# A change to a kernel

A Trainium2 kernel in Tile for eight cores. Each change is traced through the code before it is run; then its result is given, and at the end why.

## The inputs

From the reference program:

~~~python
D_MODEL = 2048
BATCH = 1
SEQ = 256
DEPTH = 1
MIX_WIDTH = D_MODEL
CONV_WIDTH = MIX_WIDTH // 2
CONV_GROUPS = 8
CONV_K = 3
ATTN_WIDTH = MIX_WIDTH - CONV_WIDTH
N_DIFF_HEADS = 8
DIFF_DK = ATTN_WIDTH // N_DIFF_HEADS // 2
DIFF_DV = 2 * DIFF_DK
FFN_DIM = 5632
Q_BLOCK = 128
EPS = 1e-6
IN_COLS = 3 * CONV_WIDTH + 3 * ATTN_WIDTH
kernel_name = "hybrid_conv_diffattn_macaron_block"
_drawn_inputs = setup_float32
def setup_float32(seed: int = 0) -> dict:
    key = jax.random.key(0)
    ks = jax.random.split(key, 20)
    f32 = jnp.float32
    def w(k, shape, fan_in):
        return jax.random.normal(k, shape, f32) * fan_in ** -0.5
    def gain(k, shape):
        return 1.0 + 0.05 * jax.random.normal(k, shape, f32)
    return {
        "x": jax.random.normal(ks[0], (BATCH, SEQ, D_MODEL), f32),
        "ffn1_norm": gain(ks[1], (DEPTH, D_MODEL)),
        "ffn1_w_gate": w(ks[2], (DEPTH, D_MODEL, FFN_DIM), D_MODEL),
        "ffn1_w_up": w(ks[3], (DEPTH, D_MODEL, FFN_DIM), D_MODEL),
        "ffn1_w_down": w(ks[4], (DEPTH, FFN_DIM, D_MODEL), FFN_DIM),
        "mix_norm": gain(ks[5], (DEPTH, D_MODEL)),
        "w_in": w(ks[6], (DEPTH, D_MODEL, IN_COLS), D_MODEL),
        "conv_w": w(ks[7], (DEPTH, CONV_K, CONV_WIDTH), CONV_K),
        "lambda_q1": 0.1 * jax.random.normal(ks[8], (DEPTH, DIFF_DK), f32),
        "lambda_k1": 0.1 * jax.random.normal(ks[9], (DEPTH, DIFF_DK), f32),
        "lambda_q2": 0.1 * jax.random.normal(ks[10], (DEPTH, DIFF_DK), f32),
        "lambda_k2": 0.1 * jax.random.normal(ks[11], (DEPTH, DIFF_DK), f32),
        "subln_w": gain(ks[12], (DEPTH, DIFF_DV)),
        "w_out": w(ks[13], (DEPTH, MIX_WIDTH, D_MODEL), MIX_WIDTH),
        "ffn2_norm": gain(ks[14], (DEPTH, D_MODEL)),
        "ffn2_w_gate": w(ks[15], (DEPTH, D_MODEL, FFN_DIM), D_MODEL),
        "ffn2_w_up": w(ks[16], (DEPTH, D_MODEL, FFN_DIM), D_MODEL),
        "ffn2_w_down": w(ks[17], (DEPTH, FFN_DIM, D_MODEL), FFN_DIM),
        "final_norm": gain(ks[18], (D_MODEL,)),
    }
def setup_float32(seed=0):
    import zlib
    import numpy as np
    out = dict(_drawn_inputs(seed))
    spreads = {}
    factors = {'lambda_k1': 8.0, 'lambda_q2': 8.0, 'subln_w': 2.925, 'ffn2_norm': 3.661}
    for name, (base, spread) in spreads.items():
        noise = np.random.default_rng([zlib.crc32(name.encode()), seed]).standard_normal(out[name].shape)
        drawn = base * np.exp(spread * noise) if base else spread * noise
        out[name] = __import__('jax').numpy.asarray(drawn.astype(out[name].dtype))
    for name, factor in factors.items():
        out[name] = (out[name] * factor).astype(out[name].dtype)
    return out
def setup_inputs():
    return {k: jnp.asarray(v).astype(jnp.bfloat16) for k, v in setup_float32(0).items()}
~~~

## The kernel

This version passes the check below. Lines that stand in the diff are not repeated here, as marked.

~~~python
import math
import numpy as np
from concourse import mybir
import concourse.bass as bass
ALL = [list(range(8))]
A8 = ("core_a", "core_b", "hbm")
F32 = mybir.dt.float32
BF = mybir.dt.bfloat16
# ... lines 9 to 14 stand in the diff
FF = 704
SQD = math.sqrt(2048.0)
def input_shard_spec():
    return {
        "ffn1_w_gate": (None, None, A8),
        "ffn1_w_up": (None, None, A8),
        "ffn1_w_down": (None, A8, None),
        "w_in": (None, None, "core_a"),
        "w_out": (None, A8, None),
        "ffn2_w_gate": (None, None, A8),
        "ffn2_w_up": (None, None, A8),
        "ffn2_w_down": (None, A8, None),
    }
def _const_tables():
    t = np.zeros((128, 272), np.float32)
    t[:, 0:128] = np.eye(128)
    for p in range(128):
        t[p, 128 + p % 16] = 1.0
    q = np.arange(128)[:, None]
    k = np.arange(128)[None, :]
    t[:, 144:272] = np.where(k <= q, 0.0, -1e30)
    m = np.zeros((8, 128, 2), np.float32)
# ... lines 37 to 197 stand in the diff
                        o, l = (b0, b1)[gu_][:, i * 128:i * 128 + 128], wk[:, gu_, i * 128:i * 128 + 128]
# ... lines 199 to 253 stand in the diff
                    V.tensor_copy(y[:], b[:, 0:256])
                else:
# ... lines 256 to 278 stand in the diff
                        if hf == 0:
                            V.tensor_copy(ot[:, 0:1024], pb[0:16, :])
                        else:
# ... lines 282 to 378 stand in the diff
                for i in range(2):
# ... lines 380 to 400 stand in the diff
~~~

## The check

Each version is built for the chip and then run in the instruction-level simulator with its race detector on. The run must end, and the outputs must be finite and agree with the reference within bounds. A version can fail by a data race, a semaphore race, a deadlock, NaN or inf, wrong values, a read of memory that it has not written, or a refusal by the build. The simulator fills memory that was never written with NaN and refuses most reads of bytes that still belong to an earlier tile. Tile gives a tile its slot at its first write; tiles of one tag take their slots in the order in which the code first writes them, while other ready work may be reordered; a deadlock over slots is found when the kernel is built.

## Change 1, to the kernel above

~~~diff
--- before.py
+++ after.py
@@ -9,6 +9,7 @@
 ACTF = mybir.ActivationFunctionType
 ALU = mybir.AluOpType
 AX = mybir.AxisListType
+ENG = mybir.EngineType
 EPS = 1e-6
 D = 2048
 NK = 16
@@ -37,161 +38,232 @@
     m[:4, :, 0] = 1.0
     m[4:, :, 1] = 1.0
     return t, m
+class Event:
+    def __init__(self):
+        self.time = None
+class Emitter:
+    def __init__(self):
+        self.t = 0.0
+        self.procs = []
+        self.n = 0
+    def spawn(self, gen, prio):
+        self.n += 1
+        self.procs.append([prio, self.n, self.t, gen])
+    def run(self):
+        while self.procs:
+            def wake(p):
+                if isinstance(p[2], Event):
+                    return None if p[2].time is None else p[2].time
+                return p[2]
+            known = [(wake(p), p) for p in self.procs if wake(p) is not None]
+            ready = [p for w, p in known if w <= self.t + 1e-9]
+            if not ready:
+                self.t = min(w for w, _ in known)
+                continue
+            p = min(ready, key=lambda p: (p[0], p[1]))
+            try:
+                v = next(p[3])
+            except StopIteration:
+                self.procs.remove(p)
+                continue
+            p[2] = v if isinstance(v, Event) else self.t + v
 def kernel(tc, ins, outs):
     nc = tc.nc
     out = outs[0]
     V, S, G, T = nc.vector, nc.scalar, nc.gpsimd, nc.tensor
+    em = Emitter()
     tab_np, msk_np = _const_tables()
     tab_d = nc.inline_tensor(tab_np, name="ctab")
     msk_d = nc.inline_tensor(msk_np, name="cmsk")
     pid_s = nc.sync.partition_id()
     pid_g = nc.gpsimd.partition_id()
+    def sync_after(later, earlier):
+        tc.add_manual_dep(later.ins, earlier.ins.name,
+                          mybir.DependencyInfo(mybir.DependencyClass.Sync, mybir.DependencyReason.DATA),
+                          reason="dma pacing")
     with (
         tc.sbuf_pool(name="wp", bufs=1) as wp,
         tc.sbuf_pool(name="cp", bufs=1) as cp,
         tc.sbuf_pool(name="ap", bufs=1) as ap,
         tc.sbuf_pool(name="sp", bufs=2) as sp,
-        tc.psum_pool(name="pp", bufs=8) as pp,
+        tc.psum_pool(name="pp", bufs=3) as pp,
+        tc.manual_schedule(engines={ENG.PE, ENG.Activation, ENG.DVE, ENG.Pool, ENG.SP}),
     ):
-        def bank(name):
-            return pp.tile([128, 512], F32, tag="bank", name=name)
-        def bank_bf(name):
-            return pp.tile([128, 1024], BF, tag="bank", name=name)
+        def bank(h, name):
+            return pp.tile([128, 512], F32, tag=f"g{h}", name=name)
+        def bank_bf(h, name):
+            return pp.tile([128, 1024], BF, tag=f"g{h}", name=name)
+        def obank(name):
+            return pp.tile([128, 512], F32, tag="o", name=name, bufs=2)
+        def mm(o, lhsT, rhs, n, start, stop):
+            T.matmul(o, lhsT=lhsT, rhs=rhs, start=start, stop=stop, skip_group_check=True)
+            em.t += max(n, 50) / 1950.0
+        def tr(o, in_, idn):
+            T.transpose(o, in_, idn)
+            em.t += 128 / 1950.0
+        S.preload_act_table(ACTF.Ln)
         x_sb = [cp.tile([128, D], BF, name=f"x{h}") for h in range(2)]
         xin = ins["x"]
-        nc.sync.dma_start(out=x_sb[0][:], in_=xin[0, 0:128, :])
+        for c in range(2):
+            nc.sync.dma_start(out=x_sb[0][:, 1024 * c:1024 * c + 1024], in_=xin[0, 0:128, 1024 * c:1024 * c + 1024])
+        vec1 = cp.tile([16, 128], BF, name="vec1")
         vecs = cp.tile([128, 128], BF, name="vecs")
         V.memset(vecs[:], 0.0)
-        for i, n in enumerate(["ffn1_norm", "mix_norm", "ffn2_norm"]):
-            nc.scalar.dma_start(out=vecs[16 * i:16 * i + 16, :], in_=ins[n][0].rearrange("(a b) -> a b", b=128))
-        nc.scalar.dma_start(out=vecs[48:64, :], in_=ins["final_norm"][:].rearrange("(a b) -> a b", b=128))
-        nc.scalar.dma_start(out=vecs[64:65, :], in_=ins["subln_w"][:, :])
         tab = cp.tile([128, 272], BF, name="tab")
         nc.gpsimd.dma_start(out=tab[:], in_=tab_d[:, :])
+        nc.gpsimd.dma_start(out=vec1[:], in_=ins["ffn1_norm"][0].rearrange("(a b) -> a b", b=128))
         ident = tab[:, 0:128]
         sel1 = tab[:, 128:144]
         cmask = tab[:, 144:272]
-        selown = cp.tile([128, 16], BF, name="selown")
-        nc.gpsimd.dma_start(out=selown[:], in_=tab_d[:, bass.ds(pid_g * 16, 16)])
-        msk = cp.tile([128, 2], F32, name="msk")
-        nc.gpsimd.dma_start(out=msk[:], in_=msk_d[bass.ds(pid_g, 1), :, :].rearrange("a p c -> (a p) c"))
-        for k in range(3):
-            nc.gpsimd.dma_start(out=vecs[96 + 2 * k:98 + 2 * k, :],
-                                in_=ins["conv_w"][0, k, bass.ds((pid_g % 4) * 256, 256)].rearrange("(i b) -> i b", b=128))
-        lamv = cp.tile([128, 4, 64], BF, name="lamv")
-        for i, n in enumerate(["lambda_q1", "lambda_k1", "lambda_q2", "lambda_k2"]):
-            nc.scalar.dma_start(out=lamv[:, i, :], in_=ins[n][:, :].to_broadcast([128, 64]))
-        def load_gu(f):
+        pace = []
+        arrive = {}
+        clock = [2.2]
+        def wload(out_ap, in_ap, nbytes, key=None, depth=3):
+            d = nc.sync.dma_start(out=out_ap, in_=in_ap)
+            if len(pace) >= depth + 6:
+                sync_after(d, pace[-depth])
+            pace.append(d)
+            clock[0] += nbytes / 330e3
+            if key is not None:
+                arrive[key] = clock[0] + 1.0
+            return d
+        def load_gu(f, first=False):
             wg = ins[f + "_w_gate"][0].rearrange("(k p) c -> p k c", p=128)
             wu = ins[f + "_w_up"][0].rearrange("(k p) c -> p k c", p=128)
             tiles = []
             for i in range(8):
                 w = wp.tile([128, 2, 2, FF], BF, tag=f"gu{i}", name=f"gu{i}_{f}")
-                nc.sync.dma_start(out=w[:, :, 0, :], in_=wg[:, 2 * i:2 * i + 2, :])
-                nc.sync.dma_start(out=w[:, :, 1, :], in_=wu[:, 2 * i:2 * i + 2, :])
+                wload(w[:, :, 0, :], wg[:, 2 * i:2 * i + 2, :], 128 * 2 * FF * 2)
+                wload(w[:, :, 1, :], wu[:, 2 * i:2 * i + 2, :], 128 * 2 * FF * 2, (f, "gu", i))
                 tiles.append(w)
-                if i == 0 and f == "ffn1":
+                if i == 0 and first:
                     nc.sync.dma_start(out=x_sb[1][:], in_=xin[0, 128:256, :])
+                    clock[0] += 1.6
             return tiles
         def load_down(f):
             wd = ins[f + "_w_down"][0]
             tiles = []
             for k in range(5):
                 w = wp.tile([128, D], BF, tag=f"wd{k}", name=f"wd{k}_{f}")
-                nc.sync.dma_start(out=w[:], in_=wd[128 * k:128 * k + 128, :])
+                wload(w[:], wd[128 * k:128 * k + 128, :], 128 * D * 2, (f, "wd", k))
                 tiles.append(w)
             w = wp.tile([128, D], BF, tag="wd5", name=f"wd5_{f}")
-            G.memset(w[64:128, :], 0.0)
-            nc.sync.dma_start(out=w[0:64, :], in_=wd[640:704, :])
+            wload(w[0:64, :], wd[640:704, :], 64 * D * 2, (f, "wd", 5))
             tiles.append(w)
             return tiles
-        gu1 = load_gu("ffn1")
+        clock[0] += 1.6
+        gu1 = load_gu("ffn1", True)
+        for i, n in enumerate(["mix_norm", "ffn2_norm"]):
+            nc.gpsimd.dma_start(out=vecs[16 * i:16 * i + 16, :], in_=ins[n][0].rearrange("(a b) -> a b", b=128))
+        nc.gpsimd.dma_start(out=vecs[32:48, :], in_=ins["final_norm"][:].rearrange("(a b) -> a b", b=128))
+        nc.gpsimd.dma_start(out=vecs[64:65, :], in_=ins["subln_w"][:, :])
+        for k in range(3):
+            nc.gpsimd.dma_start(out=vecs[96 + 2 * k:98 + 2 * k, :],
+                                in_=ins["conv_w"][0, k, bass.ds((pid_g % 4) * 256, 256)].rearrange("(i b) -> i b", b=128))
+        selown = cp.tile([128, 16], BF, name="selown")
+        nc.gpsimd.dma_start(out=selown[:], in_=tab_d[:, bass.ds(pid_g * 16, 16)])
+        msk = cp.tile([128, 2], F32, name="msk")
+        nc.gpsimd.dma_start(out=msk[:], in_=msk_d[bass.ds(pid_g, 1), :, :].rearrange("a p c -> (a p) c"))
+        lamv = cp.tile([128, 4, 64], BF, name="lamv")
+        for i, n in enumerate(["lambda_q1", "lambda_k1", "lambda_q2", "lambda_k2"]):
+            nc.gpsimd.dma_start(out=lamv[:, i, :], in_=ins[n][:, :].to_broadcast([128, 64]))
         wd1 = load_down("ffn1")
         win = wp.tile([128, 4, 4, 3, 256], BF, name="win")
         wi_v = ins["w_in"][0].rearrange("(kk k p) (j c) -> kk p k j c", p=128, k=4, j=3)
         off = nc.sync.snap((pid_s % 4) * 256)
-        for kk in range(4):
-            for j in range(3):
-                nc.sync.dma_start(out=win[:, kk, :, j, :], in_=wi_v[kk, :, :, j, bass.ds(off, 256)])
+        for j in range(3):
+            for kk in range(4):
+                wload(win[:, kk, :, j, :], wi_v[kk, :, :, j, bass.ds(off, 256)], 128 * 4 * 256 * 2, ("win", j))
         wo = wp.tile([128, 2, D], BF, name="wo")
-        nc.sync.dma_start(out=wo[:], in_=ins["w_out"][0].rearrange("(i p) c -> p i c", p=128))
-        gu2 = load_gu("ffn2")
-        wd2 = load_down("ffn2")
-        sel05 = cp.tile([128, 16], BF, name="sel05")
-        V.tensor_scalar(sel05[:], sel1, 0.5, None, op0=ALU.mult)
+        wov = ins["w_out"][0].rearrange("(i p) c -> p i c", p=128)
+        for i in range(2):
+            wload(wo[:, i, :], wov[:, i, :], 128 * D * 2, ("wo", i))
+        late = {}
         ones_f = cp.tile([128, 128], F32, name="ones_f")
         V.memset(ones_f[:], 1.0)
-        mhalf = cp.tile([128, 16], F32, name="mhalf")
-        V.memset(mhalf[:], -0.5)
+        epsD = cp.tile([128, 2], F32, name="epsD")
+        V.memset(epsD[:, 0:1], EPS)
+        g1T = cp.tile([128, 16], F32, name="g1T")
         gT = cp.tile([128, 128], F32, name="gT")
-        ps = bank_bf("ps_vec")
-        T.transpose(ps[:, 0:128], vecs[:], ident)
-        V.tensor_copy(gT[:], ps[:, 0:128])
-        def rsqrt(dst, src, w):
-            G.tensor_tensor(dst, src, mhalf[:, 0:w], op=ALU.pow)
-        hT1 = []
-        for h in range(2):
-            x = x_sb[h]
-            ss = sp.tile([128, 4], F32, tag="ss", name=f"ss{h}")
-            j1 = sp.tile([128, 1024], BF, tag="sg", name=f"j1{h}")
-            j2 = sp.tile([128, 1024], BF, tag="sg", name=f"j2{h}")
-            S.activation(j1[:], x[:, 0:1024], ACTF.Square, accum_out=ss[:, 0:1])
-            V.scalar_tensor_tensor(j2[:], x[:, 1024:2048], 1.0, x[:, 1024:2048], op0=ALU.mult, op1=ALU.mult,
-                                   accum_out=ss[:, 1:2])
-            V.tensor_scalar(ss[:, 2:3], ss[:, 0:1], ss[:, 1:2], D * EPS, op0=ALU.add, op1=ALU.add)
-            rsqrt(ss[:, 3:4], ss[:, 2:3], 1)
-            hx = sp.tile([128, D], BF, tag="part", bufs=3, name=f"hx{h}")
-            V.tensor_scalar(hx[:], x[:], ss[:, 3:4], SQD, op0=ALU.mult, op1=ALU.mult)
-            hT = sp.tile([128, NK, 128], BF, tag="part", bufs=3, name=f"hT1_{h}")
-            for hf in range(2):
-                ps = bank_bf(f"psx{h}{hf}")
-                for c in range(8):
-                    cc_ = hf * 8 + c
-                    T.transpose(ps[:, c * 128:c * 128 + 128], hx[:, cc_ * 128:cc_ * 128 + 128], ident)
-                if hf == 0:
-                    V.tensor_tensor(hT[:, 0:8, :], ps[:].rearrange("p (c t) -> p c t", c=8),
-                                    gT[:, 0:8].unsqueeze(2).to_broadcast([128, 8, 128]), op=ALU.mult)
-                else:
-                    for c in range(8):
-                        S.activation(hT[:, 8 + c, :], ps[:, c * 128:c * 128 + 128], ACTF.Copy,
-                                     scale=gT[:, 8 + c:9 + c])
-            hT1.append(hT)
-        gmix = cp.tile([128, 3, NK, 16], F32, name="gmix")
-        for i in range(3):
-            V.tensor_scalar(gmix[:, i, :, :], gT[:, 16 + 16 * i:32 + 16 * i].unsqueeze(2).to_broadcast([128, NK, 16]),
-                            SQD, None, op0=ALU.mult)
-        lp = sp.tile([128, 2, 64], F32, name="lp")
-        lr = cp.tile([128, 8], F32, name="lr")
-        V.tensor_tensor(lp[:, 0, :], lamv[:, 0, :], lamv[:, 1, :], op=ALU.mult)
-        V.tensor_tensor(lp[:, 1, :], lamv[:, 2, :], lamv[:, 3, :], op=ALU.mult)
-        V.tensor_reduce(lr[:, 0:2], lp[:], axis=AX.X, op=ALU.add)
-        nlam = cp.tile([128, 1], F32, name="nlam")
-        subl = cp.tile([128, 1], F32, name="subl")
-        V.tensor_scalar(subl[:], gT[:, 64:65], msk[:, 1:2], 0.8 * math.sqrt(128.0), op0=ALU.mult, op1=ALU.mult)
-        cdiag = cp.tile([128, 3, 2, 128], BF, name="cdiag")
-        for k in range(3):
-            for i in range(2):
-                V.tensor_scalar(cdiag[:, k, i, :], ident, gT[:, 96 + 2 * k + i:97 + 2 * k + i], msk[:, 0:1],
-                                op0=ALU.mult, op1=ALU.mult)
+        sel05 = cp.tile([128, 16], BF, name="sel05")
         qz = [ap.tile([128, 2, 2, 128], BF, name=f"qz{h}") for h in range(2)]
         for h in range(2):
-            G.memset(qz[h][:], 0.0)
+            V.memset(qz[h][:], 0.0)
         kT = ap.tile([128, 2, 256], BF, name="kT")
         u = ap.tile([128, 2, 258], BF, name="u")
-        G.memset(u[:], 0.0)
+        V.memset(u[:], 0.0)
         v_sb = [ap.tile([128, 2, 128], BF, name=f"v{h}") for h in range(2)]
+        ps = bank_bf(0, "ps_vec1")
+        T.transpose(ps[:, 0:16], vec1[:], ident[0:16, 0:16])
+        V.tensor_copy(g1T[:], ps[:, 0:16])
+        V.tensor_scalar(sel05[:], sel1, 0.5, None, op0=ALU.mult)
+        def rsqrt(dst, src, n, p=128):
+            S.activation(dst, src, ACTF.Ln, scale=1.0 / n, bias=epsD[0:p, 0:1])
+            S.activation(dst, dst, ACTF.Exp, scale=-0.5)
         rs_names = [(s, h) for s in ("f1", "mx", "f2") for h in range(2)]
         rcv = {n: ap.tile([128, D], BF, name=f"rcv_{n[0]}{n[1]}") for n in rs_names if n[0] != "f2"}
         for h in range(2):
             rcv[("f2", h)] = rcv[("f1", h)]
         hag = {n: ap.tile([128, 8, 256], BF, name=f"hag_{n[0]}{n[1]}") for n in rs_names}
         xT = {n: ap.tile([128, 256], F32, name=f"xT_{n[0]}{n[1]}") for n in rs_names}
-        def gate_up(h, hfn, w, aT, nm):
-            b0, b1, b2 = bank(f"g_{nm}"), bank(f"u_{nm}"), bank(f"t_{nm}")
-            def wk_(k):
-                return w[k // 2][:, k % 2, :, :]
+        gmix = cp.tile([128, 3, NK, 16], F32, name="gmix")
+        lr = cp.tile([128, 8], F32, name="lr")
+        nlam = cp.tile([128, 1], F32, name="nlam")
+        subl = cp.tile([128, 1], F32, name="subl")
+        cdiag = cp.tile([128, 3, 2, 128], BF, name="cdiag")
+        def late_consts():
+            ps = bank_bf(0, "ps_vec")
+            T.transpose(ps[:, 0:128], vecs[:], ident)
+            V.tensor_copy(gT[:], ps[:, 0:128])
+            for i in range(3):
+                V.tensor_copy(gmix[:, i, :, :], gT[:, 16 * i:16 * i + 16].unsqueeze(2).to_broadcast([128, NK, 16]))
+            lp = sp.tile([128, 2, 64], F32, name="lp")
+            V.tensor_tensor(lp[:, 0, :], lamv[:, 0, :], lamv[:, 1, :], op=ALU.mult)
+            V.tensor_tensor(lp[:, 1, :], lamv[:, 2, :], lamv[:, 3, :], op=ALU.mult)
+            V.tensor_reduce(lr[:, 0:2], lp[:], axis=AX.X, op=ALU.add)
+            V.tensor_scalar(subl[:], gT[:, 64:65], msk[:, 1:2], 0.8, op0=ALU.mult, op1=ALU.mult)
+            for k in range(3):
+                for i in range(2):
+                    V.tensor_scalar(cdiag[:, k, i, :], ident, gT[:, 96 + 2 * k + i:97 + 2 * k + i], msk[:, 0:1],
+                                    op0=ALU.mult, op1=ALU.mult)
+        hT1 = {}
+        def first_norm(h):
+            x = x_sb[h]
+            ss = sp.tile([128, 8], F32, tag="ss", name=f"ss{h}")
+            j1 = sp.tile([128, 1536], BF, tag="j1", name=f"j1{h}", bufs=1)
+            j2 = sp.tile([128, 512], BF, tag="j2", name=f"j2{h}", bufs=1)
+            S.activation(j1[:, 0:1024], x[:, 0:1024], ACTF.Square, accum_out=ss[:, 0:1])
+            V.scalar_tensor_tensor(j2[:], x[:, 1536:2048], 1.0, x[:, 1536:2048], op0=ALU.mult, op1=ALU.mult,
+                                   accum_out=ss[:, 1:2])
+            S.activation(j1[:, 1024:1536], x[:, 1024:1536], ACTF.Square, accum_out=ss[:, 2:3])
+            V.tensor_scalar(ss[:, 3:4], ss[:, 0:1], ss[:, 1:2], ss[:, 2:3], op0=ALU.add, op1=ALU.add)
+            rsqrt(ss[:, 4:5], ss[:, 3:4], D)
+            hx = sp.tile([128, D], BF, tag="part", bufs=3, name=f"hx{h}")
+            hT = sp.tile([128, NK, 128], BF, tag="part", bufs=3, name=f"hT1_{h}")
+            hT1[h] = hT
+            for hf in range(2):
+                V.tensor_scalar(hx[:, 1024 * hf:1024 * hf + 1024], x[:, 1024 * hf:1024 * hf + 1024], ss[:, 4:5], None,
+                                op0=ALU.mult)
+            for q4 in range(4):
+                ps = bank_bf(h, f"psx{h}{q4}")
+                for c in range(4):
+                    c2 = q4 * 4 + c
+                    tr(ps[:, c * 128:c * 128 + 128], hx[:, c2 * 128:c2 * 128 + 128], ident)
+                if q4 % 2 == 0:
+                    V.tensor_tensor(hT[:, 4 * q4:4 * q4 + 4, :], ps[:, 0:512].rearrange("p (c t) -> p c t", c=4),
+                                    g1T[:, 4 * q4:4 * q4 + 4].unsqueeze(2).to_broadcast([128, 4, 128]), op=ALU.mult)
+                else:
+                    for c in range(4):
+                        S.activation(hT[:, 4 * q4 + c, :], ps[:, c * 128:c * 128 + 128], ACTF.Copy,
+                                     scale=g1T[:, 4 * q4 + c:4 * q4 + c + 1])
+        sem_list = []
+        def gate_up(h, hfn, w, aT, nm, f):
+            b0, b1, b2 = bank(h, f"g_{nm}"), bank(h, f"u_{nm}"), bank(h, f"t_{nm}")
             for k in range(NK):
-                wk, r = wk_(k), hfn(k)
+                ta = arrive[(f, "gu", k // 2)]
+                if ta > em.t:
+                    yield ta - em.t
+                wk, r = w[k // 2][:, k % 2, :, :], hfn(k)
                 for m in range(10):
                     if m < 8:
                         gu_, i = m // 4, m % 4
@@ -199,55 +271,62 @@
                     else:
                         i = m - 8
                         o, l = b2[:, i * 128:i * 128 + 128], wk[:, i, 512:640]
-                    T.matmul(o, lhsT=l, rhs=r, start=(k == 0 and m in (0, 4, 8)), stop=(k == NK - 1),
-                             skip_group_check=True)
-            for k in range(NK):
-                wk, r = wk_(k), hfn(k)
-                for i in range(2):
-                    T.matmul(b2[64 * i:64 * i + 64, 256:384], lhsT=wk[:, i, 640:704], rhs=r, start=False,
-                             stop=(k == NK - 1), skip_group_check=True)
+                    mm(o, l, r, 128, k == 0 and m in (0, 4, 8), k == NK - 1)
+                    if m in (3, 7, 9):
+                        yield 0
             sg = sp.tile([128, 512], F32, tag="sg", name=f"sg_{nm}")
             S.activation(sg[:], b0[:], ACTF.Silu)
             V.tensor_tensor(aT[:, 0:4, :], sg[:].rearrange("p (c t) -> p c t", c=4),
                             b1[:].rearrange("p (c t) -> p c t", c=4), op=ALU.mult)
+            for k in range(NK):
+                wk, r = w[k // 2][:, k % 2, :, :], hfn(k)
+                for i in range(2):
+                    mm(b2[64 * i:64 * i + 64, 256:384], wk[:, i, 640:704], r, 64, False, k == NK - 1)
             sg2 = sp.tile([128, 256], F32, tag="sq", name=f"sg2_{nm}")
             S.activation(sg2[:, 0:128], b2[:, 0:128], ACTF.Silu)
             S.activation(sg2[0:64, 128:256], b2[0:64, 256:384], ACTF.Silu)
             V.tensor_tensor(aT[:, 4, :], sg2[:, 0:128], b2[:, 128:256], op=ALU.mult)
             V.tensor_tensor(aT[0:64, 5, :], sg2[0:64, 128:256], b2[64:128, 256:384], op=ALU.mult)
+            yield 0
         def proj_out(lhs, rhs_fn, nk, part, nm):
             for n in range(4):
-                b = bank(f"o{n}_{nm}")
+                b = obank(f"o{n}_{nm}")
                 for k in range(nk):
-                    T.matmul(b[:], lhsT=lhs(k), rhs=rhs_fn(k, n), start=(k == 0), stop=(k == nk - 1))
-                if n % 2 == 0:
-                    S.copy(part[:, n * 512:n * 512 + 512], b[:])
+                    mm(b[:], lhs(k), rhs_fn(k, n), 512, k == 0, k == nk - 1)
+                    if k % 2 == 1 and k < nk - 1:
+                        yield 0
+                sl = slice(n * 512, n * 512 + 512)
+                if n == 3:
+                    S.copy(part[:, 1536:1792], b[:, 0:256])
+                    V.tensor_copy(part[:, 1792:2048], b[:, 256:512])
+                elif n == 1:
+                    V.tensor_copy(part[:, sl], b[:])
                 else:
-                    V.tensor_copy(part[:, n * 512:n * 512 + 512], b[:])
-        n_sems = 12
+                    S.copy(part[:, sl], b[:])
+                yield 0
         with tc.collective(
             replica_groups=ALL,
             shared_outs=[rcv[n][:] for n in rs_names if n[0] != "f2"] + [hag[n][:] for n in rs_names],
-            sems=n_sems,
+            sems=12,
         ) as cc:
             sems = list(cc.sems)
-            def exchange(key, part, sel, prev, gi):
-                nm = f"{key[0]}{key[1]}"
+            def exchange(key, part, sel, prev, gi, done):
+                st, h = key
+                nm = f"{st}{h}"
                 s1, s2 = sems.pop(), sems.pop()
                 r = rcv[key]
                 inc = cc.remote_dma_broadcast_einops(r[:], part[:], remote_sem=s1, rearrange="R (S t) f -> S (R t) f")
                 cc.wait_inc(s1, inc, acquire=[r[:]])
-                b = bank(f"red_{nm}")
+                b = bank(h, f"red_{nm}")
                 first = True
                 if prev is None:
-                    xs = x_sb[key[1]]
+                    xs = x_sb[h]
                     for c in range(NK):
-                        T.matmul(b[:, c * 16:c * 16 + 16], lhsT=xs[:, c * 128:c * 128 + 128], rhs=selown[:],
-                                 start=first, stop=False, skip_group_check=True)
+                        mm(b[:, c * 16:c * 16 + 16], xs[:, c * 128:c * 128 + 128], selown[:], 16, first, False)
                         first = False
+                yield 4.5
                 for c in range(NK):
-                    T.matmul(b[:, c * 16:c * 16 + 16], lhsT=r[:, c * 128:c * 128 + 128], rhs=sel,
-                             start=first, stop=(c == NK - 1), skip_group_check=True)
+                    mm(b[:, c * 16:c * 16 + 16], r[:, c * 128:c * 128 + 128], sel, 16, first, c == NK - 1)
                     first = False
                 y = xT[key]
                 if prev is None:
@@ -256,23 +335,24 @@
                     V.tensor_tensor(y[:], xT[prev][:], b[:, 0:256], op=ALU.add)
                 sq = sp.tile([128, 256], F32, tag="sq", name=f"sq_{nm}")
                 S.activation(sq[:], y[:], ACTF.Square)
+                xg = sp.tile([128, 256], F32, tag="xg", name=f"xg_{nm}")
+                V.tensor_tensor(xg[:], y[:], gmix[:, gi, :, :].rearrange("p c t -> p (c t)"), op=ALU.mult)
                 rd = sp.tile([128, 16], F32, tag="rd", name=f"rd_{nm}")
                 V.tensor_reduce(rd[:], sq[:].rearrange("p (c t) -> p t c", t=16), axis=AX.X, op=ALU.add)
-                b2 = bank(f"st_{nm}")
-                T.matmul(b2[:, 0:16], lhsT=ones_f[:], rhs=rd[:], start=True, stop=True)
-                se = sp.tile([128, 32], F32, tag="se", name=f"se_{nm}")
-                V.tensor_scalar(se[:, 0:16], b2[:, 0:16], D * EPS, None, op0=ALU.add)
-                rsqrt(se[:, 16:32], se[:, 0:16], 16)
-                xg = sp.tile([128, 256], F32, tag="xg", name=f"xg_{nm}")
-                V.tensor_tensor(xg[:], y[:], gmix[:, gi, :, :].rearrange("p c t -> p (c t)"), op=ALU.mult)
+                yield 1.7
+                b2 = bank(h, f"st_{nm}")
+                mm(b2[:, 0:16], ones_f[:], rd[:], 100, True, True)
+                se = sp.tile([128, 16], F32, tag="se", name=f"se_{nm}")
+                rsqrt(se[:], b2[:, 0:16], D)
                 hh = sp.tile([128, 256], BF, tag="hh", name=f"hh_{nm}")
                 V.tensor_tensor(hh[:].rearrange("p (c t) -> p c t", t=16), xg[:].rearrange("p (c t) -> p c t", t=16),
-                                se[:, 16:32].unsqueeze(1).to_broadcast([128, NK, 16]), op=ALU.mult)
+                                se[:].unsqueeze(1).to_broadcast([128, NK, 16]), op=ALU.mult)
                 dst = hag[key]
-                if key[0] == "f2":
+                if st == "f2":
+                    yield 1.1
                     ot = sp.tile([16, D], BF, tag="part", bufs=3, name=f"ot_{nm}")
                     for hf in range(2):
-                        pb = bank_bf(f"fo_{nm}{hf}")
+                        pb = bank_bf(h, f"fo_{nm}{hf}")
                         for c in range(8):
                             c2 = hf * 8 + c
                             T.transpose(pb[0:16, c * 128:c * 128 + 128], hh[:, c2 * 16:c2 * 16 + 16], ident)
@@ -282,97 +362,102 @@
                             S.copy(ot[:, 1024:2048], pb[0:16, :])
                     inc = cc.remote_dma_broadcast_einops(dst[:].rearrange("p r f -> p (r f)"), ot[:], remote_sem=s2,
                                                          repeat="R t f -> S (R t) f")
+                    cc.wait_inc(s2, inc, acquire=[dst[:]])
+                    nc.sync.dma_start(out=out[0, h * 128:h * 128 + 128, :], in_=dst[:].rearrange("p r f -> p (r f)"))
                 else:
                     inc = cc.remote_dma_broadcast_einops(dst[:], hh[:], remote_sem=s2, repeat="R p f -> S p R f")
-                cc.wait_inc(s2, inc, acquire=[dst[:]])
+                    cc.wait_inc(s2, inc, acquire=[dst[:]])
+                done.time = em.t + 4.5
             def hag_fn(key):
                 t = hag[key]
                 return lambda c: t[:, :, c * 16:c * 16 + 16]
-            def ffn(st, hfns, gu, wd, prev, gi):
-                aTs = []
-                for h in range(2):
-                    aT = ap.tile([128, 6, 128], BF, tag=f"aT{h}", name=f"aT_{st}{h}")
-                    V.memset(aT[64:128, 5, :], 0.0)
-                    aTs.append(aT)
-                for h in range(2):
-                    gate_up(h, hfns[h], gu, aTs[h], f"{st}{h}")
-                for h in range(2):
-                    part = sp.tile([128, D], BF, tag="part", bufs=3, name=f"part_{st}{h}")
-                    proj_out(lambda k: aTs[h][:, k, :], lambda k, n: wd[k][:, n * 512:n * 512 + 512], 6, part,
-                             f"{st}{h}")
-                    exchange((st, h), part, sel05[:], None if prev is None else (prev, h), gi)
-            ffn("f1", [lambda c, t=hT1[h]: t[:, c, :] for h in range(2)], gu1, wd1, None, 0)
-            S.activation(lr[:, 2:4], lr[:, 0:2], ACTF.Exp)
-            V.tensor_scalar(nlam[:], lr[:, 3:4], lr[:, 2:3], -0.2, op0=ALU.subtract, op1=ALU.add)
-            for h in range(2):
+            aT1 = [ap.tile([128, 6, 128], BF, tag=f"aT{h}", name=f"aT_{h}") for h in range(2)]
+            guB_done = Event()
+            kv_ready = [Event(), Event()]
+            def attn_head(h, i, p01, P0, fin, ob, vr):
+                q = qz[h]
+                nk = 128 * (h + 1)
+                yield 0.9
+                sb = bank(h, f"sc{h}{i}")
+                for c2 in range(2):
+                    o = sb[:, c2 * 256:c2 * 256 + nk]
+                    mm(o, q[:, i, c2, :], kT[:, i, 0:nk], nk, c2 == 0, False)
+                    mm(sb[:, c2 * 256 + nk - 128:c2 * 256 + nk], ident, cmask, 128, False, c2 == 1)
+                mx = sp.tile([128, 8], F32, tag=f"mx{i}", name=f"mx{h}{i}")
+                pr_ = sp.tile([128, 2, 256], BF, tag=f"pr{i}", name=f"pr{h}{i}", bufs=1)
+                dg = sp.tile([128, 2, 128], BF, tag=f"dg{i}", name=f"dg{h}{i}", bufs=1)
+                V.tensor_reduce(mx[:, 0:2], sb[:].rearrange("p (c k) -> p c k", c=2)[:, :, 0:nk], axis=AX.X, op=ALU.max)
+                V.tensor_scalar(mx[:, 2:4], mx[:, 0:2], -0.125, None, op0=ALU.mult)
+                for c2 in range(2):
+                    S.activation(pr_[:, c2, 0:nk], sb[:, c2 * 256:c2 * 256 + nk], ACTF.Exp,
+                                 bias=mx[:, 2 + c2:3 + c2], scale=0.125, accum_out=mx[:, 4 + c2:5 + c2])
+                V.reciprocal(mx[:, 6:8], mx[:, 4:6])
+                V.tensor_scalar(dg[:, 0, :], ident, mx[:, 6:7], None, op0=ALU.mult)
+                V.tensor_scalar(dg[:, 1, :], ident, mx[:, 7:8], nlam[:, 0:1], op0=ALU.mult, op1=ALU.mult)
+                yield 3.0 if h else 2.6
+                ab = bank(h, f"ab{h}{i}")
+                for kb in range(h + 1):
+                    for c2 in range(2):
+                        mm(ab[:, kb * 128:kb * 128 + 128], pr_[:, c2, kb * 128:kb * 128 + 128], dg[:, c2, :], 128,
+                           kb == 0 and c2 == 0, c2 == 1)
+                aTb = sp.tile([128, 2, 128], BF, tag=f"aTb{i}", name=f"aTb{h}{i}", bufs=1)
+                V.tensor_copy(aTb[:, 0:h + 1, :], ab[:, 0:nk].rearrange("p (b t) -> p b t", t=128))
+                yield 0.7
+                if vr.time is None or vr.time > em.t:
+                    yield vr
+                for kb in range(h + 1):
+                    mm(ob[:, i * 128:i * 128 + 128], aTb[:, kb, :], v_sb[kb][:, i, :], 128, i == 0 and kb == 0, kb == h)
+                fin.time = em.t
+            def mixer(h, done):
                 hf = hag_fn(("f1", h))
-                p0, p1 = bank(f"pj0{h}"), bank(f"pj1{h}")
-                for k in range(NK):
-                    r = hf(k)
-                    for m in range(6):
-                        j, i = m // 2, m % 2
-                        o = p0[:, m * 128:m * 128 + 128] if m < 4 else p1[:, (m - 4) * 128:(m - 4) * 128 + 128]
-                        T.matmul(o, lhsT=win[:, k // 4, k % 4, j, i * 128:i * 128 + 128], rhs=r,
-                                 start=(k == 0 and m in (0, 4)), stop=(k == NK - 1), skip_group_check=True)
+                q = qz[h]
+                p0 = bank(h, f"pj0{h}")
+                p1 = bank(h, f"pj1{h}")
+                P0 = sp.tile([128, 2, 128], F32, tag="P0", name=f"P0_{h}")
+                vT = sp.tile([128, 2, 128], BF, tag="vT", name=f"vT_{h}")
+                ob = obank(f"ob{h}")
                 tk = slice(h * 128, h * 128 + 128)
-                q = qz[h]
-                for c2 in range(2):
-                    pr = slice(64 * c2, 64 * c2 + 64)
-                    V.tensor_copy(q[pr, :, c2, :], p0[pr, 0:256].rearrange("p (i t) -> p i t", i=2))
-                P0 = sp.tile([128, 256], F32, tag="P0", name=f"P0_{h}")
-                S.copy(P0[:], p0[:, 0:256])
-                V.tensor_copy(kT[:, :, tk], p0[:, 256:512].rearrange("p (i t) -> p i t", i=2))
-                vT = sp.tile([128, 2, 128], BF, tag="vT", name=f"vT_{h}")
+                vr = Event()
+                fins = [Event(), Event()]
+                def tile_mm(j, i, o, st):
+                    ta = arrive[("win", j)]
+                    if ta > em.t:
+                        yield ta - em.t
+                    for k in range(NK):
+                        mm(o, win[:, k // 4, k % 4, j, i * 128:i * 128 + 128], hf(k), 128, st and k == 0, k == NK - 1)
+                        if k % 4 == 3:
+                            yield 0
+                for i in range(2):
+                    for j in range(2):
+                        yield from tile_mm(j, i, p0[:, (2 * i + j) * 128:(2 * i + j) * 128 + 128], i == 0 and j == 0)
+                        if j == 0:
+                            for c2 in range(2):
+                                pr = slice(64 * c2, 64 * c2 + 64)
+                                V.tensor_copy(q[pr, i, c2, :], p0[pr, 2 * i * 128:2 * i * 128 + 128])
+                            S.copy(P0[:, i, :], p0[:, 2 * i * 128:2 * i * 128 + 128])
+                        else:
+                            V.tensor_copy(kT[:, i, tk], p0[:, (2 * i + 1) * 128:(2 * i + 1) * 128 + 128])
+                    em.spawn(attn_head(h, i, p0, P0, fins[i], ob, vr), 1 + h)
+                for i in range(2):
+                    yield from tile_mm(2, i, p1[:, i * 128:i * 128 + 128], i == 0)
                 S.copy(vT[:], p1[:, 0:256].rearrange("p (i t) -> p i t", i=2))
                 G.tensor_tensor(u[:, :, 2 + h * 128:130 + h * 128], kT[:, :, tk], vT[:], op=ALU.mult)
-                bc = bank(f"cv{h}")
+                yield 0.6
+                pv = bank_bf(h, f"pv{h}")
+                for i in range(2):
+                    tr(pv[:, i * 128:i * 128 + 128], vT[:, i, :], ident)
+                V.tensor_copy(v_sb[h][:], pv[:, 0:256].rearrange("p (i t) -> p i t", i=2))
+                vr.time = em.t + 0.6
+                yield 0.6
+                bc = bank(h, f"cv{h}")
                 for i in range(2):
                     for k in range(3):
-                        T.matmul(bc[:, i * 128:i * 128 + 128], lhsT=cdiag[:, k, i, :],
-                                 rhs=u[:, i, h * 128 + k:h * 128 + k + 128],
-                                 start=(i == 0 and k == 0), stop=(k == 2), skip_group_check=True)
+                        mm(bc[:, i * 128:i * 128 + 128], cdiag[:, k, i, :],
+                           u[:, i, h * 128 + k:h * 128 + k + 128], 128, i == 0 and k == 0, k == 2)
                 yc = sp.tile([128, 256], F32, tag="yc", name=f"yc_{h}")
-                V.tensor_tensor(yc[:], P0[:], bc[:, 0:256], op=ALU.mult)
-                pv = bank_bf(f"pv{h}")
-                for i in range(2):
-                    T.transpose(pv[:, i * 128:i * 128 + 128], vT[:, i, :], ident)
-                V.tensor_copy(v_sb[h][:], pv[:, 0:256].rearrange("p (i t) -> p i t", i=2))
-                nk = 128 * (h + 1)
-                sb = [bank(f"sc{h}{i}") for i in range(2)]
-                mx = sp.tile([128, 16], F32, tag="mx", name=f"mx{h}")
-                pr_ = sp.tile([128, 4, 256], BF, tag="pr", name=f"pr{h}")
-                dg = sp.tile([128, 4, 128], BF, tag="dg", name=f"dg{h}")
-                for i in range(2):
-                    for c2 in range(2):
-                        o = sb[i][:, c2 * 256:c2 * 256 + nk]
-                        T.matmul(o, lhsT=q[:, i, c2, :], rhs=kT[:, i, 0:nk], start=(c2 == 0), stop=False,
-                                 skip_group_check=True)
-                        T.matmul(sb[i][:, c2 * 256 + nk - 128:c2 * 256 + nk], lhsT=ident, rhs=cmask, start=False,
-                                 stop=(c2 == 1), skip_group_check=True)
-                    V.tensor_reduce(mx[:, 2 * i:2 * i + 2], sb[i][:].rearrange("p (c k) -> p c k", c=2)[:, :, 0:nk],
-                                    axis=AX.X, op=ALU.max)
-                    V.tensor_scalar(mx[:, 4 + 2 * i:6 + 2 * i], mx[:, 2 * i:2 * i + 2], -0.125, None, op0=ALU.mult)
-                    for c2 in range(2):
-                        jx = 2 * i + c2
-                        S.activation(pr_[:, jx, 0:nk], sb[i][:, c2 * 256:c2 * 256 + nk], ACTF.Exp,
-                                     bias=mx[:, 4 + jx:5 + jx], scale=0.125, accum_out=mx[:, 8 + jx:9 + jx])
-                    V.reciprocal(mx[:, 12 + 2 * i:14 + 2 * i], mx[:, 8 + 2 * i:10 + 2 * i])
-                    V.tensor_scalar(dg[:, 2 * i, :], ident, mx[:, 12 + 2 * i:13 + 2 * i], None, op0=ALU.mult)
-                    V.tensor_scalar(dg[:, 2 * i + 1, :], ident, mx[:, 13 + 2 * i:14 + 2 * i], nlam[:, 0:1],
-                                    op0=ALU.mult, op1=ALU.mult)
-                aTb = sp.tile([128, 2, 2, 128], BF, tag="aTb", name=f"aTb{h}")
-                ob = bank(f"ob{h}")
-                for i in range(2):
-                    ab = bank(f"ab{h}{i}")
-                    for kb in range(h + 1):
-                        for c2 in range(2):
-                            T.matmul(ab[:, kb * 128:kb * 128 + 128],
-                                     lhsT=pr_[:, 2 * i + c2, kb * 128:kb * 128 + 128], rhs=dg[:, 2 * i + c2, :],
-                                     start=(kb == 0 and c2 == 0), stop=(c2 == 1), skip_group_check=True)
-                    V.tensor_copy(aTb[:, i, 0:h + 1, :], ab[:, 0:nk].rearrange("p (b t) -> p b t", t=128))
-                    for kb in range(h + 1):
-                        T.matmul(ob[:, i * 128:i * 128 + 128], lhsT=aTb[:, i, kb, :], rhs=v_sb[kb][:, i, :],
-                                 start=(i == 0 and kb == 0), stop=(kb == h), skip_group_check=True)
+                V.tensor_tensor(yc[:], P0[:].rearrange("p i t -> p (i t)"), bc[:, 0:256], op=ALU.mult)
+                for i in range(2):
+                    yield fins[i]
                 os_ = sp.tile([128, 256], BF, tag="os", name=f"os{h}")
                 jq = sp.tile([128, 256], F32, tag="sq", name=f"jq{h}")
                 st = sp.tile([128, 8], F32, tag="st", name=f"st{h}")
@@ -380,21 +465,71 @@
                     S.activation(jq[:, i * 128:i * 128 + 128], ob[:, i * 128:i * 128 + 128], ACTF.Square,
                                  accum_out=st[:, i:i + 1])
                 V.tensor_copy(os_[:], ob[:, 0:256])
-                V.tensor_scalar(st[:, 2:4], st[:, 0:2], 128 * EPS, None, op0=ALU.add)
-                rsqrt(st[:, 4:6], st[:, 2:4], 2)
+                rsqrt(st[:, 4:6], st[:, 0:2], 128)
                 dr = sp.tile([128, 2, 128], BF, tag="dr", name=f"dr{h}")
-                bt = bank(f"bt{h}")
                 for i in range(2):
                     V.tensor_scalar(dr[:, i, :], ident, st[:, 4 + i:5 + i], None, op0=ALU.mult)
-                    T.matmul(bt[:, i * 128:i * 128 + 128], lhsT=os_[:, i * 128:i * 128 + 128], rhs=dr[:, i, :],
-                             start=(i == 0), stop=True, skip_group_check=True)
+                yield 1.8
+                bt = bank(h, f"bt{h}")
+                for i in range(2):
+                    mm(bt[:, i * 128:i * 128 + 128], os_[:, i * 128:i * 128 + 128], dr[:, i, :], 128, i == 0, True)
                 yT = sp.tile([128, 2, 128], BF, tag="yT", name=f"yT{h}")
                 V.scalar_tensor_tensor(yT[:].rearrange("p i t -> p (i t)"), bt[:, 0:256], subl[:, 0:1], yc[:],
                                        op0=ALU.mult, op1=ALU.add)
+                yield 0.6
                 part = sp.tile([128, D], BF, tag="part", bufs=3, name=f"part_mx{h}")
-                proj_out(lambda k: yT[:, k, :], lambda k, n: wo[:, k, n * 512:n * 512 + 512], 2, part, f"mx{h}")
-                exchange(("mx", h), part, sel1, ("f1", h), 1)
-            ffn("f2", [hag_fn(("mx", h)) for h in range(2)], gu2, wd2, "mx", 2)
-            for h in range(2):
-                nc.sync.dma_start(out=out[0, h * 128:h * 128 + 128, :],
-                                  in_=hag[("f2", h)][:].rearrange("p r f -> p (r f)"))
+                yield from proj_out(lambda k: yT[:, k, :], lambda k, n: wo[:, k, n * 512:n * 512 + 512], 2, part,
+                                    f"mx{h}")
+                yield from exchange(("mx", h), part, sel1, ("f1", h), 1, done)
+            gu1_done = [Event(), Event()]
+            gu2_done = [Event(), Event()]
+            def half(h):
+                aT = aT1[h]
+                yield 5.0 + 1.5 * h
+                first_norm(h)
+                if h == 1:
+                    S.preload_act_table(ACTF.Silu)
+                yield 1.0
+                t = hT1[h]
+                yield from gate_up(h, lambda c: t[:, c, :], gu1, aT, f"f1{h}", "ffn1")
+                gu1_done[h].time = em.t
+                if h == 0:
+                    yield gu1_done[1]
+                else:
+                    S.preload_act_table(ACTF.Ln)
+                    clock[0] = max(clock[0], em.t)
+                    late["gu"] = load_gu("ffn2")
+                    S.activation(lr[:, 2:4], lr[:, 0:2], ACTF.Exp)
+                    V.tensor_scalar(nlam[:], lr[:, 3:4], lr[:, 2:3], -0.2, op0=ALU.subtract, op1=ALU.add)
+                yield max(0.0, arrive[("ffn1", "wd", 5)] - em.t)
+                part = sp.tile([128, D], BF, tag="part", bufs=3, name=f"part_f1{h}")
+                yield from proj_out(lambda k: aT[0:(64 if k == 5 else 128), k, :],
+                                    lambda k, n: wd1[k][0:(64 if k == 5 else 128), n * 512:n * 512 + 512], 6, part,
+                                    f"f1{h}")
+                e1, e2, e3 = Event(), Event(), Event()
+                if h == 1:
+                    late["wd"] = load_down("ffn2")
+                yield from exchange(("f1", h), part, sel05[:], None, 0, e1)
+                yield e1
+                yield from mixer(h, e2)
+                if h == 1:
+                    S.preload_act_table(ACTF.Silu)
+                yield e2
+                yield from gate_up(h, hag_fn(("mx", h)), late["gu"], aT, f"f2{h}", "ffn2")
+                gu2_done[h].time = em.t
+                if h == 0:
+                    yield gu2_done[1]
+                else:
+                    S.preload_act_table(ACTF.Ln)
+                part = sp.tile([128, D], BF, tag="part", bufs=3, name=f"part_f2{h}")
+                yield from proj_out(lambda k: aT[0:(64 if k == 5 else 128), k, :],
+                                    lambda k, n: late["wd"][k][0:(64 if k == 5 else 128), n * 512:n * 512 + 512], 6, part,
+                                    f"f2{h}")
+                yield from exchange(("f2", h), part, sel05[:], ("mx", h), 2, e3)
+            def consts():
+                yield 14.0
+                late_consts()
+            em.spawn(half(0), 1)
+            em.spawn(half(1), 2)
+            em.spawn(consts(), 0)
+            em.run()
~~~

### Trace

1. The diff, hunk by hunk.
 - Imports: `ENG` is added.
 - Setup: `Event`/`Emitter` order generators by an estimated clock `em.t`. `tc.manual_schedule` names PE, Activation, DVE, Pool and SP. The PSUM pool goes from one tag of 8 slots to `g0` and `g1` of 3 each plus `o` of 2. Loads gain `sync_after` pacing and an `arrive` table. `vec1`/`g1T` carry the first gain; `vecs` rows shift to 0, 16, 32. The wd5 `memset` goes. `rsqrt` becomes Ln then Exp with `epsD`. `late_consts` and `first_norm` are new functions.
 - Gate/up: becomes a generator over `g{h}` banks with yields.
 - `proj_out`: uses `obank`, its copies split.
 - `exchange`: `g{h}` banks, `done` event, f2 output store moved inside.
 - Mixer: `attn_head` spawned per head, `P0` is [128,2,128], score tags per head.
 - Tail: `half(0)`, `half(1)` and `consts()` are spawned and `em.run()` emits all.

2. PSUM space. Tags `g0`, `g1` inherit `bufs=3`, and `o` has `bufs=2`: 3+3+2 = 8 tiles. `[128, 512]` F32 is 2 KiB and `[128, 1024]` BF is 2 KiB, one bank each. The Trainium skill's PSUM page gives 8 banks of 2 KiB per partition, so the pool fits exactly. No spare bank exists outside these tags.

3. First gain and norm. `vec1` has 16 partitions, loaded whole by the Pool DMA; the transpose uses `ident[0:16, 0:16]` and yields [128,16], copied to `g1T`. Square sums cover 0:1024, 1024:1536 and 1536:2048 with no gap. Ln takes `epsD[0:p, 0:1]`, which `V.memset(epsD[:, 0:1], EPS)` writes earlier. scale 1/D and exp(-0.5 ln) give the reciprocal root of the mean. Right.

4. Removed zeroing. Do rows 64:128 of wd5 or of `aT[:, 5, :]` reach a matmul unwritten? `aT[0:(64 if k == 5 else 128), k, :]` and the same slice on `wd1[k]` restrict the contraction to 64 rows. Those rows are never read.

5. Shifted rows of `vecs`. mix, ffn2, final at 0, 16, 32 match `gT[:, 16 * i:16 * i + 16]`; subln stays at 64 and conv at 96 to 101. All come from `ps_vec` in `late_consts`, whose DMA and memset writers precede it in code. Consistent; where `ps_vec` gets its bank is still to be followed.

6. Emission clock at the start. Setup uses `T.transpose`, which does not advance `em.t`, so the three spawns happen at 0. `consts()` has priority 0 and does `yield 14.0`: its wake is 14.0. `half(0)` yields 5.0 and `half(1)` 6.5.

7. `first_norm(0)` at 5.0: 16 `tr` at 128/1950 = 0.066 give em.t = 6.05. Banks `psx00` to `psx03` rotate through the three `g0` slots after `ps_vec1`; each is read by DVE or ACT and depends on nothing later on PE. Then `yield 1.0` makes the wake 7.05. Half 1 runs its norm at 6.5 to 7.55, in `g1`. Closed.

8. Arrival times. `clock[0]` is 2.2 + 1.6 = 3.8. One weight load is 128·2·704·2 = 360448 bytes, or 1.092. gu0: clock 5.98, arrive 6.98. The x load adds 1.6. gu1: 9.77, arrive 10.77. gu2: 11.95, arrive 12.95. gu3: 14.14, arrive 15.14. The last, gu7, arrives near 23.9.

9. `gate_up(0)` starts at about 7.55. At k=0, m=0..3 writes `g_f10`, m=4..7 writes `u_f10`, m=8,9 writes `t_f10`. All three `g0` slots are now taken. Their first readers, `S.activation(sg[:], b0[:], ACTF.Silu)` and what follows, are emitted after the loop over k = 0..15 ends; `t_f10` waits longer, for the 64-wide pass.

10. Where does 14.0 fall? k=2,3 run from 10.77 (20 matmuls, 1.31) in half 0, then half 1 takes the same to about 13.4. Half 0 then does k=4 and 5: from about 13.4 each k costs 0.656, with `yield 0` after m = 3, 7, 9. em.t passes 14.0 within k=4 or 5. At that `yield 0` consts, with priority 0, is ready and is picked by `min(ready, key=...)`. Even a microsecond of error in these sums leaves 14.0 between 7.55 and 23.9, where k=14,15 first become possible.

11. `late_consts` then calls `bank_bf(0, "ps_vec")`, tag `g0`, and emits `T.transpose(ps[:, 0:128], vecs[:], ident)` as the next PE instruction. Can it get a slot? The three slots of `g0` belong to `g_f10`, `u_f10`, `t_f10`. `ps_vec1` and the `psx0*` tiles were released to those very three. The tag `o` and `g1` do not serve `g0`.

12. Could a slot come free before PE must run it? Releasing `g_f10` needs the Silu on ACT, which needs the k=15 matmuls into `b0`. Those are emitted after the transpose. Could they go ahead of it? The scope names `ENG.PE` in `tc.manual_schedule`, so PE takes its instructions in the emitted order; that is the purpose of the Emitter. The Trainium skill's TensorE page states that matmuls start and complete in program order and only weight loads are pulled ahead. So the transpose waits for Silu, Silu waits for k=15, and k=15 sits behind the transpose: a cycle.

13. Does any branch dodge it? `em.t` cannot make consts run before `gate_up(0)`, since that opens its banks at about 7.6, and it cannot be later, since consts outranks every other process. If PE were freely ordered, the ready matmuls could overtake; the printed scope argues against that, though the scope's own code is not printed.

14. Remaining places, briefly. In the mixer, `p0`, `sc`, `p1` share `g{h}`, but the readers of `sc` are DVE and ACT instructions already emitted, so the waits end. `ob` holds one `o` slot while the other half's `proj_out` turns over the second. `sync_after` points to an earlier SP load. The tag `part` has 3 slots: `hT1_1` takes `hx0`'s slot after its transposes. Two accumulators in one bank keep a single start per bank. Nothing here precedes the finding.

15. Weighing. The shift to 3 slots for `g0` and the transpose emitted at 14.0 in the middle of an open accumulation over those 3 slots form a wait cycle in every run, since emission is deterministic, and it is met before any output or numeric matter. Forecast: the build finds a deadlock over the PSUM slots of `g0`. The doubt left is the freedom that `manual_schedule` allows PE.

Verdict before the run: it deadlocks (chance of passing: 10 in 100).

### Result

The version deadlocked.

~~~text
concourse.bass_interp.DeadlockException: Deadlock detected!
Tile ps_vec_426 (needed by I-427, InstMatmult from kernel.py::216) is waiting for a slot of tag 'g0' of pool 'pp' (bufs=3); all of that tag's slots are held by g_f10_328, t_f10_330, u_f10_329.
Tile gu0_ffn2_752 (needed by I-753, InstDMACopy from kernel.py::122) is waiting for a slot of tag 'gu0' of pool 'wp' (bufs=1); all of that tag's slots are held by gu0_ffn1_126.
If the tiles on a line above must be live at the same time, raise bufs= for their tag or give some of them another tag.
Core 0, ins I-428, InstTensorCopy from kernel.py::217 deadlocked waiting for instruction I-427, InstMatmult from kernel.py::216 to complete in instruction I-428
Core 0, ins I-429, InstTensorCopy from kernel.py::219 deadlocked waiting for instruction I-428, InstTensorCopy from kernel.py::217 to complete in instruction I-429
Core 0, ins I-430, InstTensorCopy from kernel.py::219 deadlocked waiting for instruction I-428, InstTensorCopy from kernel.py::217 to complete in instruction I-430
Core 0, ins I-430, InstTensorCopy from kernel.py::219 deadlocked waiting for instruction I-429, InstTensorCopy from kernel.py::219 to start in instruction I-430
Core 0, ins I-431, InstTensorCopy from kernel.py::219 deadlocked waiting for instruction I-430, InstTensorCopy from kernel.py::219 to start in instruction I-431
Core 0, ins I-433, InstTensorTensor from kernel.py::221 deadlocked waiting for instruction I-431, InstTensorCopy from kernel.py::219 to start in instruction I-433
Core 0, ins I-434, InstTensorTensor from kernel.py::222 deadlocked waiting for instruction I-433, InstTensorTensor from kernel.py::221 to start in instruction I-434
Core 0, ins I-435, InstTensorReduce from kernel.py::223 deadlocked waiting for instruction I-433, InstTensorTensor from kernel.py::221 to complete in instruction I-435
Core 0, ins I-435, InstTensorReduce from kernel.py::223 deadlocked waiting for 
~~~

## Trying a fix

Steps 11 and 12 found this fault: `ps_vec_426` waits for tag `g0` (bufs=3), held by `g_f10_328`, `u_f10_329` and `t_f10_330`; `gu0_ffn2_752` waits behind them. The repair must give `ps_vec` a slot outside `g0`; tag `o` is still idle at 14.0.

~~~diff
--- before.py
+++ after.py
@@ -213,5 +213,5 @@
         cdiag = cp.tile([128, 3, 2, 128], BF, name="cdiag")
         def late_consts():
-            ps = bank_bf(0, "ps_vec")
+            ps = pp.tile([128, 1024], BF, tag="o", name="ps_vec", bufs=2)
             T.transpose(ps[:, 0:128], vecs[:], ident)
             V.tensor_copy(gT[:], ps[:, 0:128])
~~~

Tag `o` has two slots and no `proj_out` or `ob` tile is open while `gate_up` accumulates. `V.tensor_copy(gT[:], ps[:, 0:128])` follows at once and releases the slot, so the transpose waits only for its loads. The tile is one bank, so the total stays 3+3+2 = 8. Each half later keeps at most one `o` tile open. The risk left is a second fault in the mixer or the exchanges that the early deadlock hid. Chance of passing: 77 in 100.

The patched version passed the check.

The run confirms that `ps_vec` in tag `o` removes the deadlock and that no second fault fails the check; no chip ran it. The patch cures the fault and gives up no part of the change.

The forecast's "waits only for its loads" is false: the transpose also waits for `V.memset(vecs[:], 0.0)` and for its turn on PE. Its "while `gate_up` accumulates" is assured for the ffn1 pass; in ffn2 the other half may still hold an `o` tile. Its "must give `ps_vec` a slot outside `g0`" is too strict: emitting `late_consts` once `gate_up` of half 0 has emitted the readers of its three banks would also break the cycle.

## Why change 1 failed

The deciding rule is that a tile waits for a free slot of its own tag, even when another tag of the pool has one idle. The message gives the wait for `g0` and its three holders; that `o` was idle comes from the code. The holders can be released only after their k=15 matmuls, which are emitted behind the transpose that waits for the slot. The order of emission comes from the code, and the deadlock fits PE keeping that order under `manual_schedule`.

Before the change, `ps_vec` was written ahead of any `gate_up`, from a single tag of 8 slots.

On a chip. The build stops while the instructions are being ordered, so no program exists and nothing reaches a chip.

The trace in hindsight. The forecast was right, with the true cause. Steps 11 and 12 decided it.

Step 10 is false in "Half 0 then does k=4 and 5: from about 13.4". gu2 arrives at 12.95, and half 0 outranks half 1, so it preempts at half 1's yield near 13.00; of k=2,3 half 1 has then done only k=2 and four matmuls of k=3. Half 0 reaches 13.66 after k=4, and 14.0 is passed in k=5, at the yield near 14.18. The conclusion survives.

Steps 12 and 13 rested on the unprinted meaning of `manual_schedule`; the message fits PE holding its emitted order. Step 14 named no second fault, and the patched version passed.

To carry over. When hand-ordered generators interleave on PE, check at each yield which tiles of a tag are open with uses not yet emitted, and whether any process that can run there asks for more slots of that tag than are left.
